# A change to a kernel

A Trainium2 kernel in raw Bass. Each change is traced through the code before it is run; then its result is given, and at the end why.

## The inputs

From the reference program:

~~~python
D_MODEL = 1024
BATCH = 1
SEQ = 512
DEPTH = 2
DEC_BATCH = 8
DEC_SEQ = 8
PAST_LEN = 512
PAGE_SIZE = 128
N_A_LAYERS = DEPTH // 2
N_B_LAYERS = DEPTH - N_A_LAYERS
HGRN_EXPAND = 128
HGRN_HEADS = D_MODEL // HGRN_EXPAND
HGRN_DK = HGRN_EXPAND
HGRN_DV = D_MODEL // HGRN_HEADS
HGRN_FD = HGRN_HEADS * HGRN_DK
HGRN_CHUNK = 64
FOX_HEAD_DIM = 64
FOX_HEADS = D_MODEL // FOX_HEAD_DIM
FOX_SCALE = FOX_HEAD_DIM ** -0.5
Q_BLOCK = 128
D_FF = ((8 * D_MODEL // 3 + 127) // 128) * 128
CONV_W = 3
EPS = 1e-6
kernel_name = "yoco_hgrn2_fox_convffn_step"
~~~

The reference program's inputs, by name, type and shape:

~~~text
x_prompt: float32 [1, 512, 1024]
x_sample: float32 [8, 8, 1024]
cache_k: float32 [40, 128, 16, 64]
cache_v: float32 [40, 128, 16, 64]
cache_logf: float32 [40, 128, 16]
state_hgrn: float32 [1, 8, 8, 128, 128]
state_conv: float32 [2, 8, 2, 2816]
page_table: int32 [8, 4]
norm_mix: float32 [2, 1024]
norm_ffn: float32 [2, 1024]
hgrn_w_in: float32 [1, 1024, 4096]
hgrn_lb_param: float32 [1, 1024]
hgrn_onorm: float32 [1, 128]
hgrn_w_o: float32 [1, 1024, 1024]
kv_norm: float32 [1024]
w_kvf: float32 [1024, 2064]
fox_b_f: float32 [16]
k_norm: float32 [64]
fox_w_qg: float32 [1, 1024, 2048]
q_norm: float32 [1, 64]
fox_w_o: float32 [1, 1024, 1024]
ffn_w_in: float32 [2, 1024, 5632]
ffn_conv_w: float32 [2, 3, 2816]
ffn_conv_b: float32 [2, 2816]
ffn_w_out: float32 [2, 2816, 1024]
~~~

## The kernel

This version passes the check below. Parts that the changes do not touch are left out, as marked.

~~~python
from contextlib import ExitStack
import concourse.bass as bass
from concourse import mybir
F32 = mybir.dt.float32
F32R = mybir.dt.float32r
BF16 = mybir.dt.bfloat16
U8 = mybir.dt.uint8
I32 = mybir.dt.int32
ALU = mybir.AluOpType
ACT = mybir.ActivationFunctionType
AX = mybir.AxisListType
P = 128
SEQ = 512
NSEQ = 8
DSEQ = 8
NS = NSEQ * DSEQ
T = SEQ + NS
HALF = T // 2
DT = 8
FT = 22
HEADS = 8
FOX = 16
CH = 128
# ... lines 24 to 31 stand in the diff
B_MIX, B_WO0, B_FI0, B_FO0, B_KV, B_QG, B_WO1, B_FI1, B_FO1 = 0, 32, 40, 84, 108, 125, 141, 149, 193
T_MIX, T_WO0, T_FI0, T_FO0, T_KV, T_QG, T_WO1, T_FI1, T_FO1 = 0, 32, 40, 84, 92, 109, 125, 133, 177
N_BLOCKS = 217
C_ID, C_MEAN, C_HEAD, C_PAIR, C_NEG, C_REP, C_SEQ, C_BLK, C_KEEP, C_KEEPC, C_OWN = 0, 128, 256, 384, 512, 640, 768, 776, 784, 1360, 1936
N_CONST = 1938
G_MIX, G_FFN, G_KV, G_ON, G_K, G_Q, G_BF, G_CW, G_CB = 0, 16, 32, 40, 41, 42, 43, 44, 44 + 2 * 3 * FT
N_GAIN = G_CB + 2 * FT
# ... lines 39 to 48 left out
def wait(eng, sem, value):
    if isinstance(value, int) and value <= 0:
        return
    eng.wait_ge(sem, value)
def build(nc, d):
    ctx = ExitStack()
    with ctx:
        def sb(name, shape, dt=F32):
            return ctx.enter_context(nc.sbuf_tensor(name, shape, dt))
        def sem(name):
            return ctx.enter_context(nc.semaphore(name))
# ... lines 60 to 68 left out
        gains = sb("gains", [P, N_GAIN])
# ... lines 70 to 72 left out
        eps = sb("eps", [P, 1])
        base = (nc.sbuf_base + 63) // 64 * 64
        end = nc.sbuf_usable_end
        class Region:
            def __init__(self, tag, offset=base):
                self.tag, self.at = tag, offset
            def __call__(self, name, shape, dt=F32, size=4):
                n = size
                for s in shape[1:]:
                    n *= s
                t = nc.alloc_sbuf_tensor_at(f"{self.tag}_{name}", shape, dt, offset=self.at)
                self.at += (n + 63) // 64 * 64
                assert self.at <= end, (self.tag, name, self.at, end)
                return t
        mx = Region("mix")
        oh = mx("oh", [P, DT, T], F32R)
# ... lines 89 to 104 stand in the diff
        S = mx("S", [P, NCH, P])
        S0 = mx("S0", [P, NSEQ, P]); S1 = mx("S1", [P, NSEQ, P])
        orr = mx("orr", [P, T]); og = mx("og", [P, T])
        osq = og
# ... lines 109 to 111 left out
        UW = 2 + SEQ + NSEQ * (2 + DSEQ)
# ... lines 113 to 116 left out
        kv = Region("kv")
# ... lines 118 to 151 left out
        cc = rms
# ... lines 153 to 159 left out
        acc = ctx.enter_context(nc.psum_tensor("acc", [P, 2, 2, 512], F32))
        aux = ctx.enter_context(nc.psum_tensor("aux", [P, 4, 512], F32))
        def S_ps(k):
            return acc[:, 0, k]
        T_ps, O_ps, D_ps, O2_ps, U_ps = acc[:, 1, 0], acc[:, 1, 1], aux[:, 0:2], aux[:, 2], aux[:, 3]
        w_in = [sem(f"w_in{i}") for i in range(RAW)]
        hi_done, lo_done, block_done, evac = sem("hi_done"), sem("lo_done"), sem("block_done"), sem("evac")
        ld_const, ld_gain, ld_mask = sem("ld_const"), sem("ld_gain"), sem("ld_mask")
        ld_h = [sem(f"ld_h{i}") for i in range(DT)]
# ... lines 169 to 181 stand in the diff
        st_in, ubuf_ok, u_ok, c0_ok, c2_ok, sil_ok, silr_ok, prod_ok, gh_ok, glo_ok, cst_ok = [sem(n) for n in (
            "st_in", "ubuf_ok", "u_ok", "c0_ok", "c2_ok", "sil_ok", "silr_ok", "prod_ok", "gh_ok", "glo_ok", "cst_ok")]
        out_cst = sem("out_cst")
        h_ok, taking = sem("h_ok"), sem("taking")
        ld_kv, pg_in, cl_in, fx_ok, fb_ok, fe_t, flf_ok, c16_ok, f_out, c_scan, rep_ps, c_ok, c_dram = [sem(n) for n in (
            "ld_kv", "pg_in", "cl_in", "fx_ok", "fb_ok", "fe_t", "flf_ok", "c16_ok", "f_out", "c_scan", "rep_ps", "c_ok", "c_dram")]
        gq_ok, kr_ok, ksq_ok, km_ps, kln_ok, krk_ok, kn_ok, v2_ok, v2_ps, vt_ok = [sem(n) for n in (
            "gq_ok", "kr_ok", "ksq_ok", "km_ps", "kln_ok", "krk_ok", "kn_ok", "v2_ok", "v2_ps", "vt_ok")]
        k_out, v_out = [sem("k_out0"), sem("k_out1")], [sem("v_out0"), sem("v_out1")]
        gx_ok, gx_t, gx_ls, gt_ok = [sem(n) for n in ("gx_ok", "gx_t", "gx_ls", "gt_ok")]
        cx_in = [sem("cx_in0"), sem("cx_in1")]
        qx_ok, sc_ps, mx_ok, ex_ok, rc_ok, t_ps, pt_ok, pv_ps, ov_ok, u_ps, go_ok, ch_ok, cl_ok = [sem(n) for n in (
            "qx_ok", "sc_ps", "mx_ok", "ex_ok", "rc_ok", "t_ps", "pt_ok", "pv_ps", "ov_ok", "u_ps", "go_ok", "ch_ok", "cl_ok")]
        kd_in, vd_in, kn_in, qb_ok, cc_ok, d_ps, dmx_ok, dex_ok, drc_ok, dpn_ok, dt_ps, dpt_ok, dpv_ps, dgo_ok, zero_ok, og_done, og_ps = [
            sem(n) for n in ("kd_in", "vd_in", "kn_in", "qb_ok", "cc_ok", "d_ps", "dmx_ok", "dex_ok", "drc_ok", "dpn_ok",
                             "dt_ps", "dpt_ok", "dpv_ps", "dgo_ok", "zero_ok", "og_done", "og_ps")]
        ah_ok, al_ok, y_out = sem("ah_ok"), sem("al_ok"), sem("y_out")
        def halves(ap):
            return ap.rearrange("p (a n) -> p a n", a=2)
# ... lines 201 to 206 stand in the diff
                assert step % RAW == 0
                self.b, self.slot, self.lap = b0 + step * i, b0 % RAW, b0 // RAW + (step // RAW) * i
        @block.sync
        def _(sp):
            sp.dma_start(h[:, 0, :], d["x"][0]).then_inc(ld_h[0], 16)
            sp.dma_start(gains[:], d["gains"]).then_inc(ld_gain, 16)
            def load(pos, src, width=1024):
                wait(sp, lo_done, pos.b - RAW + 1)
                sp.dma_start(w_raw[:, pos.slot, 0:width], src).then_inc(w_in[pos.slot], 16)
# ... lines 216 to 219 left out
            for m in range(1, DT):
                sp.dma_start(h[:, m, :], d["x"][m]).then_inc(ld_h[m], 16)
                if m == 4:
                    load(Pos(1), d["w_mix"][1])
            sp.dma_start(ident[:], d["consts"][:, C_ID:C_ID + P]).then_inc(ld_const, 16)
            sp.dma_start(mean_all[:], d["consts"][:, C_MEAN:C_MEAN + P]).then_inc(ld_const, 16)
# ... lines 226 to 232 stand in the diff
                mixer(t, 0, t)
            def plain(b0, n, w):
                with sp.Fori(0, n // 4) as i:
                    for j in range(4):
                        load(Pos(b0 + j, i, 4), row_of(w, 4 * i + j))
            def ffn(layer, b_in, b_out):
                plain(b_in, 2 * FT, d[f"w_fi{layer}"])
                with sp.Fori(0, 2) as i:
# ... lines 241 to 248 left out
            sp.wait_ge(block_done, B_KV)
            sp.wait_ge(out_cst, 16)
            sp.dma_start(pg[:], d["pages"]).then_inc(pg_in, 16)
            for dst, src in ((pair_mean[:], d["consts"][:, C_PAIR:C_PAIR + P]),
# ... lines 253 to 255 left out
                sp.dma_start(dst, src).then_inc(ld_kv, 16)
            sp.wait_ge(pg_in, 16)
# ... lines 258 to 268 left out
            def pages(n):
                at = [page(n, j) for j in range(PAGES)]
# ... lines 271 to 297 left out
        def _(act):
# ... lines 299 to 303 left out
            def square(n, m):
                if m == 0:
                    wait(act, norm_ps, n // DT)
                    nc.scalar.activation(ssq[:], h[:, 0, :], ACT.Square).then_inc(sq_done, 1)
                else:
                    wait(act, ssq_done, n)
                    nc.scalar.activation(sq[:], tile_of(h, m), ACT.Square).then_inc(sq_done, 1)
            def gain_hi(dst, m, g):
                nc.scalar.activation(tile_of(dst, m), tile_of(h, m), ACT.Copy, scale=col_of(gains, g + m)).then_inc(x_hi, 1)
            def stats(n):
                act.wait_ge(norm_ps, n + 1)
                nc.scalar.activation(halves(sq[:]), aux[:, 0:2, 0:HALF], ACT.Ln, bias=eps[:, 0:1]).then_inc(ln_done, 1)
                act.wait_ge(ln_done, n + 1)
                nc.scalar.activation(rms[:], sq[:], ACT.Exp, scale=-0.5).then_inc(rms_done, 1)
            def softlog(src, dst, ready, done, n, *used):
                for s in used:
                    wait(act, s, n)
                act.wait_ge(ready, n + 1)
                nc.scalar.activation(dst[:], src[:], ACT.Abs).then_inc(done, 1)
                act.wait_ge(done, 3 * n + 1)
# ... lines 324 to 393 stand in the diff
                if g is not None:
                    gain_hi(xh, m, g)
            nc.scalar.preload_act_table_set("natural_log_exp_and_others")
            act.wait_ge(setup, 1)
            act.wait_ge(ld_gain, 16)
            for m in range(DT):
# ... lines 400 to 404 left out
                nc.scalar.activation((ssq, sq, rms)[m and 2 - m % 2][:], h[:, m, :], ACT.Square).then_inc(sq_done, 1)
                if m == 6:
                    hi(Pos(1))
            stats(0)
            def stage0():
# ... lines 410 to 417 stand in the diff
                nc.scalar.activation(ql[:], ql[:], ACT.Exp).then_inc(q_sig, 1)
            stage0()
# ... lines 420 to 425 left out
            def ffn(layer, b_in, b_out, g_next, n_norm, h_base, s_base):
# ... lines 427 to 434 left out
                def pair(k, i):
# ... lines 436 to 439 left out
                    for dst, src in ((a_[:, 0:SEQ], u[:, 2:2 + SEQ]),
                                     (a_[:, SEQ:T].rearrange("p (n t) -> p n t", n=NSEQ),
                                      u[:, 2 + SEQ:UW].rearrange("p (n t) -> p n t", n=NSEQ)[:, :, 2:])):
                        nc.scalar.activation(dst, src, ACT.Identity, scale=col_of(gains, cw + 2 * FT + f),
                                             bias=col_of(gains, G_CB + FT * layer + f)).then_inc(c0_ok, 1)
# ... lines 445 to 588 left out
        def _(dve):
            def lo(pos, width=1024):
                dve.wait_ge(hi_done, pos.b + 1)
                nc.vector.tensor_tensor(w_lo[:, pos.slot % SPL, 0:width], w_raw[:, pos.slot, 0:width],
                                        w_hi[:, pos.slot % SPL, 0:width].bitcast(F32), ALU.subtract).then_inc(lo_done, 1)
            def gain_lo(dst, src_hi, m, g, n):
                dve.wait_ge(x_hi, n + 1)
                nc.vector.scalar_tensor_tensor(out=tile_of(dst, m), in0=tile_of(h, m), scalar=col_of(gains, g + m),
                                               in1=tile_of(src_hi, m).bitcast(F32), op0=ALU.mult, op1=ALU.subtract)\
                    .then_inc(x_lo, 1)
            def scaled(dst, b, tp, done):
                dve.wait_ge(block_done, b + 1)
                nc.vector.tensor_tensor(halves(dst), acc[:, tp, :, 0:HALF], halves(rms[:]), ALU.mult).then_inc(done, 1)
            def logsig(x, l, ready, done, n):
# ... lines 603 to 633 stand in the diff
                def new_state(c):
                    dve.wait_ge(s1_ps, 2 * td + c + 1)
                    dve.wait_ge(s0_mul, td + 1)
                    s1 = S1[:, 4 * c:4 * c + 4]
                    nc.vector.tensor_tensor(s1, s1, aux[:, 2, :].rearrange("p (n v) -> p n v", n=4), ALU.add)\
                        .then_inc(s1_ok, 1)
                if front and not (isinstance(t, int) and t == 0):
                    lo(Pos(1, t, 4))
                if rec:
                    wait(dve, gate_ok, hd)
# ... lines 644 to 679 stand in the diff
                if front:
                    wait(dve, k_ok, t)
                    scaled(fr[:], b0, 0, fr_ok)
                    dve.wait_ge(fr_ok, t + 1)
# ... lines 684 to 749 stand in the diff
            for m in range(DT):
                gain_lo(xl, xh, m, G_MIX, m)
                if m == 0:
                    lo(Pos(0))
                if m == 6:
                    lo(Pos(1))
# ... lines 756 to 763 stand in the diff
            with dve.Fori(1, 4) as i:
                mixer(2 * i, 0, True, True, True)
# ... lines 766 to 768 left out
            def add_h(m, b, tp, n_h):
                dve.wait_ge(block_done, b + 1)
                nc.vector.tensor_tensor(halves(tile_of(h, m)), halves(tile_of(h, m)), acc[:, tp, :, 0:HALF], ALU.add)\
# ... lines 772 to 774 left out
            def ffn(layer, b_in, b_out, g_next, n_norm, h_base, x_base, t_in, t_out):
# ... lines 776 to 785 left out
                def pair(k, i):
# ... lines 787 to 804 left out
                    at = a_[:, SEQ:T].rearrange("p (n t) -> p n t", n=NSEQ)
# ... lines 806 to 916 left out
            def att(k, i, cur, prev):
                def mx(x):
                    n = 8 * i + x
                    w = P * (x % 4 + 1)
                    dve.wait_ge(sc_ps, n + 1)
                    nc.vector.sem_inc(taking, 1)
                    s = S_ps(x % 2)[:, 0:w]
                    nc.vector.tensor_tensor_reduce(out=s, in0=s, in1=NC[:, k, x // 4, 0:w], scale=-1.0, scalar=3.0e38,
                                                   op0=ALU.add, op1=ALU.min, accum_out=nm[:, x:x + 1]).then_inc(mx_ok, 1)
# ... lines 926 to 1009 left out
        def _(pool):
            def add_square(n, src=sq):
                pool.wait_ge(sq_done, n + 1)
                nc.gpsimd.tensor_tensor(ssq[:], ssq[:], src[:], ALU.add).then_inc(ssq_done, 1)
# ... lines 1014 to 1021 left out
            def mixer(t, par, front, rec, tail):
                hd, td = t - 1, t - 2
                if rec and tail:
                    pool.wait_ge(ld_const, 80)
                    pool.wait_ge(s0_mul, td + 1)
                    pool.wait_ge(o_ps, td + 1)
                    pool.dma_start(S0[:].rearrange("p n v -> p (n v)"), row_of(d["s0"], hd)).then_inc(s0_in, 16)
                if rec:
                    pool.wait_ge(g_sig, hd + 1)
                    wait(pool, ogg_ok, hd)
                    nc.gpsimd.tensor_tensor(gate[:], gr[:], gl[:], ALU.mult).then_inc(gate_ok, 1)
                if front:
                    pool.wait_ge(lf_ok, t + 1)
                    nc.gpsimd.tensor_tensor(kd0[:], fl[:], fr[:], ALU.subtract).then_inc(kd0_ok, 1)
                if tail:
                    pool.wait_ge(s_step, 4 * td + 4)
                    pool.dma_start(row_of(d["hgrn_p"], td), S[:, NCH - 1]).then_inc(s_out, 16)
                    pool.wait_ge(ld_const, 80)
                    pool.wait_ge(s1_ok, 2 * td + 2)
# ... lines 1041 to 1049 stand in the diff
                    nc.gpsimd.tensor_tensor(q_[:, par], qr[:], ql[:], ALU.mult).then_inc(q_ok, 1)
                if rec:
                    pool.wait_ge(v_ok, 2 * hd + 2)
                    wait(pool, s1_ps, 2 * hd)
                    nc.gpsimd.tensor_tensor(Vb[0:NS], Vs[:].unsqueeze(1).to_broadcast([NS, NSEQ, P]),
                                            blk[0:NS, :].unsqueeze(2).to_broadcast([NS, NSEQ, P]), ALU.mult).then_inc(vb_ok, 1)
            pool.dma_start(S0[:].rearrange("p n v -> p (n v)"), d["s0"][0]).then_inc(s0_in, 16)
# ... lines 1057 to 1164 left out
        def _(pe):
            def gemm(pos, tile, tp, kts, rh, rl, first=True, last=True, wait_x=None, mid=None):
# ... lines 1167 to 1170 left out
                for j, kt in enumerate(kts):
                    if wait_x is not None:
                        pe.wait_ge(wait_x[0], wait_x[1] + kt + 1)
                    for n, (W, X) in enumerate(((w_hi, rl), (w_lo, rh), (w_hi, rh))):
                        for hf in range(2):
                            mm = nc.tensor.matmul(acc[:, tp, hf, 0:HALF], W[:, sp_, 128 * j:128 * j + 128],
# ... lines 1177 to 1179 left out
                    if mid is not None and j in mid:
                        mid[j]()
                mm.then_inc(block_done, 1)
            def norm(n, n_ssq):
                pe.wait_ge(ssq_done, n_ssq)
                for hf in range(2):
                    mm = nc.tensor.matmul(aux[:, hf, 0:HALF], mean_all[:], ssq[:, HALF * hf:HALF * hf + HALF],
# ... lines 1187 to 1210 stand in the diff
                    nc.tensor.transpose(aux[:, 3, CH * c:CH * c + CH], src[:, CH * c:CH * c + CH], ident[:])
                return nc.tensor.transpose(aux[0:NS, 2, 0:P], src[:, SEQ:T], ident[:])
            def mixer(t, par, front, rec, tail):
                hd, rp, td = t - 1, 1 - par, t - 2
                def turn_v():
                    pe.wait_ge(vT_ok, hd + 1)
                    wait(pe, orr_ok, hd)
# ... lines 1218 to 1229 stand in the diff
                        mm = nc.tensor.matmul(aux[:, 3, CH * c:CH * c + CH], kT[:, c], V[:, c], start=True, stop=True)
# ... lines 1231 to 1265 stand in the diff
                            step()
                for k, mid in enumerate(quarters):
                    if front:
                        gemm(Pos(k, t, 4), 4 * t + k, k % 2, range(DT), xh, xl,
                             mid={j: (lambda steps=steps: run(steps)) for j, steps in mid.items()})
# ... lines 1271 to 1278 stand in the diff
            norm(0, DT)
            for k in range(2, 4):
                gemm(Pos(k), k, k % 2, range(DT), xh, xl)
# ... lines 1282 to 1309 left out
            def key_mean(n):
                pe.wait_ge(ksq_ok, n + 1)
                for hf in range(2):
                    mm = nc.tensor.matmul(aux[:, hf, 0:HALF], pair_mean[:], sq[:, HALF * hf:HALF * hf + HALF], start=True, stop=True)
                mm.then_inc(km_ps, 1)
            def turn_v(k, n):
# ... lines 1316 to 1349 left out
            def att(k, i, cur, prev):
# ... lines 1351 to 1358 left out
                def turn_p(x):
# ... lines 1360 to 1362 left out
                    for j in range(tb + 1):
                        mm = nc.tensor.transpose(T_ps[:, P * j:P * j + P], Pr[:, x % 2, P * j:P * j + P], ident[:])
                    mm.then_inc(t_ps, 1)
                def pv(x):
# ... lines 1367 to 1369 left out
                    for j in range(tb + 1):
                        at = P * i if x >= 0 else P * (i - 1)
                        mm = nc.tensor.matmul(O_ps[:, 0:P], PT[:, x % 2, j, :], Vt[:, j, bass.ds(at, P)],
# ... lines 1373 to 1392 left out
                def sample_out(j):
# ... lines 1394 to 1397 left out
                    for g in range(4):
                        r, c = slice(32 * g, 32 * g + 32), slice(256 * g, 256 * g + 256)
                        v = Vd[:, j, c] if j < PAGES else Vst[:, c]
                        mm = nc.tensor.matmul(O2_ps[r, 0:256], PTd[:, j, r], v, start=(j == 0), stop=(j == PAGES),
                                              tile_position=(0, 32 * g))
# ... lines 1403 to 1423 left out
                if prev:
# ... lines 1425 to 1429 left out
                    for j in range(NCH):
                        mm = nc.tensor.transpose(U_ps[:, P * j:P * j + P], OT[:, j, :], ident[:])
# ... lines 1432 to 1459 left out
            pe.wait_ge(ld_mask, 48)
# ... lines 1461 to 1470 left out
def consts():
# ... lines 1472 to 1474 left out
    c[:, C_ID:C_ID + P] = np.eye(P)
# ... lines 1476 to 1481 left out
    c[:, C_SEQ:C_SEQ + 8] = (i[:, None] // 16 == i[None, :8])
    c[0:NS, C_BLK:C_BLK + 8] = (i[:NS, None] // 8 == i[None, :8])
# ... lines 1484 to 1493 stand in the diff
    import numpy as np
    import concourse.bacc as bacc
    from concourse.bass_utils import run_bass_kernel_spmd
    v = {k: np.asarray(a) for k, a in inputs.items()}
    def blocks(w):
        k, n = w.shape
        return w.reshape(k // P, P, n // P, P).transpose(2, 1, 0, 3).reshape(n // P, P, k)
    def vec(a):
        return a.reshape(-1, P).T
# ... lines 1503 to 1507 left out
    gains = np.zeros((P, N_GAIN), np.float32)
# ... lines 1509 to 1512 left out
    gains[:, G_K] = np.tile(v["k_norm"], 2)
    gains[:, G_Q] = np.tile(v["q_norm"][0], 2)
    gains[0:FOX, G_BF] = v["fox_b_f"]
    gains[:, G_CW:G_CB] = vec(v["ffn_conv_w"])
    gains[:, G_CB:] = vec(v["ffn_conv_b"])
    cc, masks = consts()
    wkv = v["w_kvf"]
    wl = np.zeros((wkv.shape[0], P), np.float32)
    wl[:, 0:FOX] = wkv[:, 2048:]
# ... lines 1522 to 1528 stand in the diff
        "s0": v["state_hgrn"][0].transpose(1, 2, 0, 3).reshape(HEADS, P, NSEQ * P),
        "conv_in": v["state_conv"].reshape(2, NSEQ, 2, FT, P).transpose(0, 4, 3, 1, 2).reshape(2, P, FT * 16),
        "pages": v["page_table"].reshape(1, -1),
        "cache_k": v["cache_k"].reshape(n_phys, P, 8, P).transpose(0, 3, 2, 1).reshape(n_phys, P, 8 * P),
        "cache_v": v["cache_v"].reshape(n_phys, P, 8 * P),
# ... lines 1534 to 1548 left out
    outs = {"y": (DT, P, T), "k_out": (DT, P, T), "v_out": (DT, P, T), "f_out": (FOX, T), "hgrn_p": (HEADS, P, P),
# ... lines 1550 to 1572 left out
~~~

## The check

Each version is built for the chip and then run in the instruction-level simulator with its race detector on. The run must end, and the outputs must be finite and agree with the reference within bounds. A version can fail by a data race, a semaphore race, a deadlock, NaN or inf, wrong values, a read of memory that it has not written, or a refusal by the build. The simulator fills memory that was never written with NaN and refuses most reads of bytes that still belong to an earlier tile.

## Change 1, to the kernel above

~~~diff
--- before.py
+++ after.py
@@ -24,8 +24,7 @@
 NCH = SEQ // CH
 PAGES = 4
 EPS = 1e-6
-LEVELS = [64, 32, 16, 8, 4, 2, 1]
-SAMPLE_GRAM = {3: 0, 5: 5, 6: 6, 7: 7}
+LEVELS = [1, 2, 4, 8, 16]
 RAW = 4
 SPL = 2
 FO_K = [list(range(0, 8)), list(range(8, 16)), list(range(16, FT))]
@@ -89,16 +88,16 @@
         ol = mx("ol", [P, DT, T], F32R)
         keep = mx("keep", [P, T])
         mean_head = mx("mean_head", [P, P])
-        masks = mx("masks", [P, 8, P], U8, 1)
+        masks = mx("masks", [P, 6, 32], U8, 1); masks32 = mx("masks32", [P, 6 * 32])
         blk = mx("blk", [P, 8])
         fr = mx("fr", [P, T]); fl = mx("fl", [P, T])
         qr = mx("qr", [P, T]); ql = mx("ql", [P, T])
         gr = mx("gr", [P, T]); gl = mx("gl", [P, T]); gate = mx("gate", [P, T])
         kd0 = fr
-        b_ = mx("b", [P, 2, T]); k_ = mx("k", [P, 2, T]); q_ = mx("q", [P, 2, T])
+        fd = mx("fd", [P, 2, T]); k_ = mx("k", [P, 2, T]); q_ = mx("q", [P, 2, T])
         vT = mx("vT", [P, T])
-        eb = mx("eb", [P, T]); qd = mx("qd", [P, T]); kd = mx("kd", [P, T])
-        E = mx("E", [P, 2, T]); Z = mx("Z", [P, 2, T])
+        qd = mx("qd", [P, 2, T]); dk = mx("dk", [P, 564])
+        Ad = mx("Ad", [P, NCH + 1, 32])
         A = mx("A", [P, NCH, P]); As = mx("As", [NS, NS])
         V = mx("V", [P, NCH, P]); Vs = mx("Vs", [NS, P]); Vb = mx("Vb", [P, NSEQ, P])
         kT = mx("kT", [P, NCH, P]); kTs = mx("kTs", [P, P])
@@ -169,13 +168,12 @@
         x_hi, x_lo, sq_done, ssq_done = sem("x_hi"), sem("x_lo"), sem("sq_done"), sem("ssq_done")
         norm_ps, ln_done, rms_done = sem("norm_ps"), sem("ln_done"), sem("rms_done")
         setup = sem("setup")
-        fr_ok, f_t, lf_ok, b_ok, kd0_ok, k_ok = [sem(n) for n in ("fr_ok", "f_t", "lf_ok", "b_ok", "kd0_ok", "k_ok")]
+        fr_ok, f_t, lf_ok, fd_ok, kd0_ok, k_ok = [sem(n) for n in ("fr_ok", "f_t", "lf_ok", "fd_ok", "kd0_ok", "k_ok")]
         qr_ok, q_t, ql_ok, q_sig, q_ok = [sem(n) for n in ("qr_ok", "q_t", "ql_ok", "q_sig", "q_ok")]
         gr_ok, g_t, gl_ok, g_sig, gate_ok = [sem(n) for n in ("gr_ok", "g_t", "gl_ok", "g_sig", "gate_ok")]
         vT_ok = sem("vT_ok")
-        kdd_ok, kde_ok, eb_ok, kd_ok, qd_ok = [sem(n) for n in ("kdd_ok", "kde_ok", "eb_ok", "kd_ok", "qd_ok")]
         vT_ps, v_ok, vb_ok, kT_ps, kT_ok = [sem(n) for n in ("vT_ps", "v_ok", "vb_ok", "kT_ps", "kT_ok")]
-        diff_ok, exp_ok, z_ok, gram_ps, gram_used = [sem(n) for n in ("diff_ok", "exp_ok", "z_ok", "gram_ps", "gram_used")]
+        dk_ok, z_ok, gram_ps, gram_used, a_ok = [sem(n) for n in ("dk_ok", "z_ok", "gram_ps", "gram_used", "a_ok")]
         ds_ps, s_step, o_ps, osq_ok, on_ps, oln_ok, orr_ok, og_ok, ogg_ok, oh_ok, ol_ok = [sem(n) for n in (
             "ds_ps", "s_step", "o_ps", "osq_ok", "on_ps", "oln_ok", "orr_ok", "og_ok", "ogg_ok", "oh_ok", "ol_ok")]
         s0_in, s0_mul, s1_ps, s1_ok, s1_out, s_out = [sem(n) for n in ("s0_in", "s0_mul", "s1_ps", "s1_ok", "s1_out", "s_out")]
@@ -201,6 +199,10 @@
         def level(ap, m):
             w = T if m <= 4 else SEQ
             return ap[:, 0:w].rearrange("p (n two m) -> p n two m", two=2, m=m)
+        DK_AT = {1: 0, 2: 0, 4: 288, 8: 432, 16: 504, 32: 536, 64: 552, 128: 560}
+        def decay(par, m):
+            n = (T if m <= 8 else SEQ) // m
+            return fd[:, par, :] if m == 1 else dk[:, DK_AT[m]:DK_AT[m] + n]
         block = ctx.enter_context(nc.Block())
         class Pos:
             def __init__(self, b0, i=0, step=0):
@@ -226,7 +228,7 @@
             sp.dma_start(mean_head[:], d["consts"][:, C_HEAD:C_HEAD + P]).then_inc(ld_const, 16)
             sp.dma_start(blk[:], d["consts"][:, C_BLK:C_BLK + 8]).then_inc(ld_const, 16)
             sp.dma_start(keep[:], d["consts"][:, C_KEEP:C_KEEP + T]).then_inc(ld_const, 16)
-            sp.dma_start(Z[:].rearrange("p a n -> p (a n)")[:, 0:8 * P], d["masks"]).then_inc(ld_mask, 16)
+            sp.dma_start(masks32[:], d["masks"]).then_inc(ld_mask, 16)
             for j in range(2, 4):
                 load(Pos(j), d["w_mix"][j])
             with sp.Fori(1, HEADS) as t:
@@ -324,70 +326,55 @@
                 nc.scalar.activation(dst[:], dst[:], ACT.Exp, scale=-1.0).then_inc(done, 1)
                 act.wait_ge(done, 3 * n + 2)
                 nc.scalar.activation(dst[:], dst[:], ACT.Ln, bias=1.0).then_inc(done, 1)
-            def rec_exp(hd, j):
-                w = T if LEVELS[j] <= 4 else SEQ
-                act.wait_ge(diff_ok, 7 * hd + j + 1)
-                nc.scalar.activation(E[:, j % 2, 0:w], E[:, j % 2, 0:w], ACT.Exp).then_inc(exp_ok, 1)
+            def forget(t, par):
+                act.wait_ge(lf_ok, t + 1)
+                wait(act, z_ok, 8 * (t - 1))
+                nc.scalar.activation(fd[:, par, :], fl[:], ACT.Exp).then_inc(fd_ok, 1)
+                act.wait_ge(kd0_ok, t + 1)
+                wait(act, kT_ps, t - 1)
+                nc.scalar.activation(k_[:, par, :], kd0[:], ACT.Exp).then_inc(k_ok, 1)
             def mixer(t, par, front, rec, tail):
                 hd, td = t - 1, t - 2
                 if front:
                     hi(Pos(1, t, 4))
                 if rec:
                     softlog(gr, gl, gr_ok, g_t, hd, gate_ok)
-                    act.wait_ge(b_ok, hd + 1)
-                    wait(act, s_step, 4 * hd)
-                    wait(act, s0_mul, hd)
-                    nc.scalar.activation(eb[:], b_[:, 1 - par, :], ACT.Exp).then_inc(eb_ok, 1)
-                    act.wait_ge(kdd_ok, hd + 1)
-                    nc.scalar.activation(kd[:], kd[:], ACT.Exp).then_inc(kde_ok, 1)
-                    rec_exp(hd, 0)
                 if tail:
                     act.wait_ge(o_ps, td + 1)
                     nc.scalar.activation(osq[:, 0:SEQ], aux[:, 0, :], ACT.Square).then_inc(osq_ok, 1)
-                    nc.scalar.activation(osq[:, SEQ:T], aux[:, 1, 0:NS], ACT.Square).then_inc(osq_ok, 1)
+                    nc.scalar.activation(osq[:, SEQ:T], aux[:, 2, 0:NS], ACT.Square).then_inc(osq_ok, 1)
                 if rec:
-                    rec_exp(hd, 1)
                     act.wait_ge(gl_ok, hd + 1)
                     nc.scalar.activation(gl[:], gl[:], ACT.Exp).then_inc(g_sig, 1)
                 if tail:
                     act.wait_ge(on_ps, td + 1)
                     nc.scalar.activation(orr[:, 0:SEQ], aux[:, 3, :], ACT.Ln, bias=eps[:, 0:1]).then_inc(oln_ok, 1)
-                    nc.scalar.activation(orr[:, SEQ:T], aux[:, 1, 64:64 + NS], ACT.Ln, bias=eps[:, 0:1]).then_inc(oln_ok, 1)
+                    nc.scalar.activation(orr[:, SEQ:T], aux[:, 2, 64:64 + NS], ACT.Ln, bias=eps[:, 0:1]).then_inc(oln_ok, 1)
                     act.wait_ge(oln_ok, 2 * td + 2)
                     nc.scalar.activation(orr[:], orr[:], ACT.Exp, scale=-0.5).then_inc(orr_ok, 1)
                 if front:
                     hi(Pos(2, t, 4))
-                    softlog(fr, fl, fr_ok, f_t, t, b_ok, kd0_ok)
+                    softlog(fr, fl, fr_ok, f_t, t, kd0_ok)
                 if tail:
                     act.wait_ge(ogg_ok, td + 1)
                     nc.scalar.activation(tile_of(oh, td), og[:], ACT.Copy).then_inc(oh_ok, 1)
-                if rec:
-                    rec_exp(hd, 2)
                 if front:
-                    act.wait_ge(kd0_ok, t + 1)
-                    nc.scalar.activation(k_[:, par, :], kd0[:], ACT.Exp).then_inc(k_ok, 1)
+                    forget(t, par)
                 if rec:
                     act.wait_ge(vT_ps, hd + 1)
                     nc.scalar.activation(V[:], aux[:, 3, :].rearrange("p (c s) -> p c s", c=NCH), ACT.Copy).then_inc(v_ok, 1)
                     nc.scalar.activation(Vs[:], aux[0:NS, 2, 0:P], ACT.Copy).then_inc(v_ok, 1)
                 if front:
                     hi(Pos(3, t, 4))
+                    softlog(qr, ql, qr_ok, q_t, t, q_ok)
                 if rec:
-                    rec_exp(hd, 3)
                     act.wait_ge(kT_ps, hd + 1)
                     nc.scalar.activation(kT[:], aux[:, 3, :].rearrange("p (c s) -> p c s", c=NCH), ACT.Copy).then_inc(kT_ok, 1)
                     nc.scalar.activation(kTs[0:NS, :], aux[0:NS, 2, 0:P], ACT.Copy).then_inc(kT_ok, 1)
                 if front:
-                    softlog(qr, ql, qr_ok, q_t, t, q_ok)
-                if rec:
-                    rec_exp(hd, 4)
-                if front:
                     hi(Pos(4, t, 4))
                     act.wait_ge(ql_ok, t + 1)
                     nc.scalar.activation(ql[:], ql[:], ACT.Exp).then_inc(q_sig, 1)
-                if rec:
-                    rec_exp(hd, 5)
-                    rec_exp(hd, 6)
             def out_tile(m, n_h, n_x, n_s, g):
                 act.wait_ge(h_ok, n_h)
                 square(n_s, m)
@@ -410,8 +397,7 @@
                 hi(Pos(2))
                 softlog(fr, fl, fr_ok, f_t, 0)
                 hi(Pos(3))
-                act.wait_ge(kd0_ok, 1)
-                nc.scalar.activation(k_[:, 0, :], kd0[:], ACT.Exp).then_inc(k_ok, 1)
+                forget(0, 0)
                 softlog(qr, ql, qr_ok, q_t, 0)
                 hi(Pos(4))
                 act.wait_ge(ql_ok, 1)
@@ -603,31 +589,52 @@
                 dve.wait_ge(ready, 3 * n + 3)
                 nc.vector.scalar_tensor_tensor(out=l[:], in0=x[:], scalar=0.0, in1=l[:], op0=ALU.min, op1=ALU.subtract)\
                     .then_inc(done, 1)
-            def diff(hd, rp, j):
-                m = LEVELS[j]
-                bv, ev = level(b_[:, rp], m), level(E[:, j % 2], m)
-                mid = bv[:, :, 0, m - 1:m]
-                n = bv.shape[1]
-                wait(dve, z_ok, 7 * hd + j - 1)
-                nc.vector.tensor_tensor(ev[:, :, 1, :], bv[:, :, 1, :], mid.to_broadcast([P, n, m]), ALU.subtract)
-                nc.vector.tensor_tensor(ev[:, :, 0, :], mid.to_broadcast([P, n, m]), bv[:, :, 0, :], ALU.subtract)\
-                    .then_inc(diff_ok, 1)
-            def zed(hd, rp, j):
-                m = LEVELS[j]
-                kv, qv = level(k_[:, rp], m), level(q_[:, rp], m)
-                ev, zv = level(E[:, j % 2], m), level(Z[:, j % 2], m)
-                dve.wait_ge(exp_ok, 7 * hd + j + 1)
-                nc.vector.tensor_tensor(zv[:, :, 1, :], qv[:, :, 1, :], ev[:, :, 1, :], ALU.mult)
-                nc.vector.tensor_tensor(zv[:, :, 0, :], kv[:, :, 0, :], ev[:, :, 0, :], ALU.mult).then_inc(z_ok, 1)
+            def grow(hd, rp, j):
+                m = 1 << j
+                kv, qv = level(k_[:, rp], m), level(qd[:, rp], m)
+                n = kv.shape[1]
+                dm_ = decay(rp, m)[:, 0:2 * n].rearrange("p (n two) -> p n two", two=2)
+                dve.wait_ge(z_ok, 8 * hd + j + 1)
+                wait(dve, dk_ok, 7 * hd + j)
+                if j == 0:
+                    dve.wait_ge(fd_ok, hd + 1)
+                nc.vector.tensor_tensor(kv[:, :, 0, :], kv[:, :, 0, :], dm_[:, :, 1:2].to_broadcast([P, n, m]), ALU.mult)
+                nc.vector.tensor_tensor(qv[:, :, 1, :], qv[:, :, 1, :], dm_[:, :, 0:1].to_broadcast([P, n, m]), ALU.mult)\
+                    .then_inc(z_ok, 1)
+                if m == 4:
+                    wait(dve, s0_mul, hd)
+                if m == 64:
+                    wait(dve, s_step, 4 * hd)
+                nc.vector.tensor_tensor(decay(rp, 2 * m).rearrange("p (n one) -> p n one", one=1)[:, 0:n],
+                                        dm_[:, :, 0:1], dm_[:, :, 1:2], ALU.mult).then_inc(dk_ok, 1)
             def take(hd, g):
                 wait(dve, gram_used, 8 * hd + g)
-                dve.wait_ge(gram_ps, 8 * hd + g + 1)
+                dve.wait_ge(gram_ps, 8 * hd + max(g + 1, 2))
                 nc.vector.sem_inc(taking, 1)
-                mk = masks[:, g:g + 1, :]
-                if g in SAMPLE_GRAM:
-                    nc.vector.copy_predicated(As[:], masks[0:NS, SAMPLE_GRAM[g], 0:NS], aux[0:NS, 2, P - NS:P])
-                nc.vector.copy_predicated(A[:], mk.to_broadcast([P, NCH, P]),
-                                          aux[:, g % 2, :].rearrange("p (c s) -> p c s", c=NCH)).then_inc(gram_used, 1)
+                if g < 6:
+                    n = NCH + (g < 4)
+                    at = 160 if g == 1 else 0
+                    nc.vector.copy_predicated(Ad[:, 0:n, :], masks[:, g:g + 1, :].to_broadcast([P, n, 32]),
+                                              aux[:, 1, at:at + 32 * n].rearrange("p (c s) -> p c s", c=n)).then_inc(gram_used, 1)
+                elif g == 6:
+                    for x in (0, 2):
+                        r = slice(32 * x, 32 * x + 32)
+                        tc = nc.vector.tensor_copy(A[r, :, 32 * x + 32:32 * x + 64],
+                                                   aux[r, 1, 0:P].rearrange("p (c s) -> p c s", c=NCH))
+                    tc.then_inc(gram_used, 1)
+                else:
+                    nc.vector.tensor_copy(A[0:64, :, 64:128], aux[0:64, 1, 0:256].rearrange("p (c s) -> p c s", c=NCH))\
+                        .then_inc(gram_used, 1)
+            def diagonal_blocks(hd):
+                dve.wait_ge(gram_used, 8 * hd + 6)
+                wait(dve, o_ps, hd)
+                for x in range(4):
+                    r = slice(32 * x, 32 * x + 32)
+                    nc.vector.tensor_copy(A[r, :, r], Ad[r, 0:NCH, :])
+                for x in range(2):
+                    r = slice(32 * x, 32 * x + 32)
+                    tc = nc.vector.tensor_copy(As[r, r], Ad[r, NCH, :])
+                tc.then_inc(a_ok, 1)
             def mixer(t, par, front, rec, tail):
                 hd, rp, td = t - 1, 1 - par, t - 2
                 b0 = 4 * t
@@ -644,36 +651,25 @@
                     scaled(gr[:], b0 - 1, 1, gr_ok)
                     dve.wait_ge(gr_ok, hd + 1)
                     nc.vector.sem_inc(evac, 1)
-                    pb = b_[:, rp, 0:SEQ].rearrange("p (c s) -> p c s", c=NCH)
-                    sbv = b_[:, rp, SEQ:T].rearrange("p (c s) -> p c s", c=NSEQ)
-                    wait(dve, kT_ps, hd)
-                    nc.vector.tensor_tensor(kd[:, 0:SEQ].rearrange("p (c s) -> p c s", c=NCH),
-                                            pb[:, :, CH - 1:CH].to_broadcast([P, NCH, CH]), pb, ALU.subtract)
-                    nc.vector.tensor_tensor(kd[:, SEQ:T].rearrange("p (c s) -> p c s", c=NSEQ),
-                                            sbv[:, :, DSEQ - 1:DSEQ].to_broadcast([P, NSEQ, DSEQ]), sbv, ALU.subtract)\
-                        .then_inc(kdd_ok, 1)
-                    diff(hd, rp, 0)
-                    diff(hd, rp, 1)
+                    dve.wait_ge(q_ok, hd + 1)
+                    dve.wait_ge(fd_ok, hd + 1)
+                    nc.vector.tensor_tensor(qd[:, rp], q_[:, rp], fd[:, rp], ALU.mult).then_inc(z_ok, 1)
                     logsig(gr, gl, g_t, gl_ok, hd)
-                    dve.wait_ge(kde_ok, hd + 1)
-                    nc.vector.tensor_tensor(kd[:], kd[:], k_[:, rp], ALU.mult).then_inc(kd_ok, 1)
-                    dve.wait_ge(q_ok, hd + 1)
-                    zed(hd, rp, 0)
-                if tail:
-                    new_state(0)
                 if rec:
-                    dve.wait_ge(eb_ok, hd + 1)
-                    wait(dve, o_ps, hd)
-                    nc.vector.tensor_tensor(qd[:], q_[:, rp], eb[:], ALU.mult).then_inc(qd_ok, 1)
-                    zed(hd, rp, 1)
-                    diff(hd, rp, 2)
+                    take(hd, 0)
+                    take(hd, 1)
+                    grow(hd, rp, 0)
                 if tail:
                     dve.wait_ge(orr_ok, td + 1)
                     g = gains[:, G_ON:G_ON + 1]
                     nc.vector.scalar_tensor_tensor(out=og[:, 0:SEQ], in0=aux[:, 0, :], scalar=g, in1=orr[:, 0:SEQ],
                                                    op0=ALU.mult, op1=ALU.mult).then_inc(og_ok, 1)
-                    nc.vector.scalar_tensor_tensor(out=og[:, SEQ:T], in0=aux[:, 1, 0:NS], scalar=g, in1=orr[:, SEQ:T],
+                    nc.vector.scalar_tensor_tensor(out=og[:, SEQ:T], in0=aux[:, 2, 0:NS], scalar=g, in1=orr[:, SEQ:T],
                                                    op0=ALU.mult, op1=ALU.mult).then_inc(og_ok, 1)
+                if rec:
+                    take(hd, 2)
+                    grow(hd, rp, 1)
+                if tail:
                     dve.wait_ge(og_ok, 2 * td + 2)
                     dve.wait_ge(gate_ok, td + 1)
                     nc.vector.tensor_tensor(og[:], og[:], gate[:], ALU.mult).then_inc(ogg_ok, 1)
@@ -684,66 +680,60 @@
                     nc.vector.sem_inc(evac, 1)
                     lo(Pos(2, t, 4))
                 if tail:
-                    new_state(1)
                     dve.wait_ge(oh_ok, td + 1)
                     nc.vector.tensor_tensor(tile_of(ol, td), og[:], tile_of(oh, td).bitcast(F32), ALU.subtract)\
                         .then_inc(ol_ok, 1)
                 if rec:
-                    take(hd, 0)
+                    take(hd, 3)
+                    grow(hd, rp, 2)
+                if tail:
+                    new_state(0)
                 if front:
+                    wait(dve, fd_ok, t)
                     logsig(fr, fl, f_t, lf_ok, t)
-                    dve.wait_ge(lf_ok, t + 1)
-                    nc.vector.tensor_tensor_scan(b_[:, par, :], keep[:], fl[:], 0.0, ALU.mult, ALU.add).then_inc(b_ok, 1)
                 if rec:
-                    take(hd, 1)
-                    zed(hd, rp, 2)
-                    diff(hd, rp, 3)
+                    take(hd, 4)
+                    grow(hd, rp, 3)
                 if front:
                     wait(dve, q_ok, t)
                     scaled(qr[:], b0 + 1, 1, qr_ok)
                     dve.wait_ge(qr_ok, t + 1)
                     nc.vector.sem_inc(evac, 1)
+                if tail:
+                    new_state(1)
                 if rec:
-                    take(hd, 2)
+                    take(hd, 5)
+                    grow(hd, rp, 4)
+                    diagonal_blocks(hd)
                 if front:
                     lo(Pos(3, t, 4))
-                if rec:
-                    zed(hd, rp, 3)
-                    diff(hd, rp, 4)
-                    take(hd, 3)
-                if front:
                     logsig(qr, ql, q_t, ql_ok, t)
                 if rec:
-                    zed(hd, rp, 4)
-                    diff(hd, rp, 5)
+                    take(hd, 6)
+                    grow(hd, rp, 5)
+                    take(hd, 7)
+                    grow(hd, rp, 6)
                 if front:
                     wait(dve, vT_ps, t)
                     scaled(vT[:], b0 + 2, 0, vT_ok)
                     dve.wait_ge(vT_ok, t + 1)
                     nc.vector.sem_inc(evac, 1)
-                if rec:
-                    take(hd, 4)
-                    zed(hd, rp, 5)
-                    diff(hd, rp, 6)
-                if front:
                     lo(Pos(4, t, 4))
                 if rec:
-                    take(hd, 5)
-                    zed(hd, rp, 6)
-                    take(hd, 6)
                     dve.wait_ge(ds_ps, hd + 1)
                     wait(dve, s_out, 16 * hd)
+                    dve.wait_ge(dk_ok, 7 * hd + 7)
                     dv = aux[:, 3, :].rearrange("p (c v) -> p c v", c=NCH)
                     nc.vector.tensor_copy(S[:, 0], dv[:, 0]).then_inc(s_step, 1)
                     for c in range(1, NCH):
                         dve.wait_ge(s_step, 4 * hd + c)
                         nc.vector.scalar_tensor_tensor(out=S[:, c], in0=S[:, c - 1],
-                                                       scalar=eb[:, CH * c + CH - 1:CH * c + CH],
+                                                       scalar=decay(rp, CH)[:, c:c + 1],
                                                        in1=dv[:, c], op0=ALU.mult, op1=ALU.add).then_inc(s_step, 1)
-                    take(hd, 7)
             nc.vector.memset(eps[:], EPS).then_inc(setup, 1)
             nc.vector.memset(A[:], 0.0)
             nc.vector.memset(As[:], 0.0)
+            nc.vector.memset(Ad[:], 0.0)
             nc.vector.memset(kTs[NS:P, :], 0.0)
             nc.vector.memset(Vb[NS:P], 0.0)
             dve.wait_ge(ld_gain, 16)
@@ -756,8 +746,7 @@
             dve.wait_ge(rms_done, 1)
             dve.wait_ge(ld_const, 80)
             dve.wait_ge(ld_mask, 16)
-            nc.vector.tensor_copy(masks[:].rearrange("p a n -> p (a n)"), Z[:].rearrange("p a n -> p (a n)")[:, 0:8 * P])\
-                .then_inc(setup, 1)
+            nc.vector.tensor_copy(masks[:].rearrange("p a n -> p (a n)"), masks32[:]).then_inc(setup, 1)
             dve.wait_ge(setup, 2)
             mixer(0, 0, True, False, False)
             mixer(1, 1, True, True, False)
@@ -1041,9 +1030,9 @@
                     pool.dma_start(row_of(d["hgrn_s"], td), S1[:].rearrange("p n v -> p (n v)")).then_inc(s1_out, 16)
                 if rec:
                     pool.wait_ge(s0_in, 16 * hd + 16)
-                    pool.wait_ge(eb_ok, hd + 1)
+                    pool.wait_ge(dk_ok, 7 * hd + 3)
                     wait(pool, s1_out, 16 * hd)
-                    e = eb[:, SEQ:T].rearrange("p (n t) -> p n t", n=NSEQ)[:, :, DSEQ - 1:DSEQ]
+                    e = decay(1 - par, DSEQ)[:, SEQ // DSEQ:T // DSEQ].rearrange("p (n one) -> p n one", one=1)
                     nc.gpsimd.tensor_tensor(S1[:], S0[:], e.to_broadcast([P, NSEQ, P]), ALU.mult).then_inc(s0_mul, 1)
                 if front:
                     pool.wait_ge(q_sig, t + 1)
@@ -1187,24 +1176,27 @@
                                           start=True, stop=True)
                 mm.then_inc(norm_ps, 1)
             def gram(hd, rp, g):
+                pe.wait_ge(z_ok, 8 * hd + max(g, 1))
                 if g == 0:
                     pe.wait_ge(k_ok, hd + 1)
                     pe.wait_ge(q_ok, hd + 1)
-                    lhs, rhs = k_[:, rp], q_[:, rp]
+                wait(pe, gram_used, 8 * hd + (0 if g == 1 else g))
+                lhs, rhs = k_[:, rp], q_[:, rp] if g == 0 else qd[:, rp]
+                if g < 6:
+                    at = 160 if g == 1 else 0
+                    for c in range(NCH + (g < 4)):
+                        for x in range(4):
+                            r, s = slice(32 * x, 32 * x + 32), CH * c + 32 * (x if c < NCH else x % 2)
+                            mm = nc.tensor.matmul(aux[r, 1, at + 32 * c:at + 32 * c + 32], lhs[:, s:s + 32], rhs[:, s:s + 32],
+                                                  start=True, stop=True, tile_position=(0, 32 * x))
                 else:
-                    pe.wait_ge(z_ok, 7 * hd + g)
-                    lhs = rhs = Z[:, (g - 1) % 2]
-                wait(pe, gram_used, 8 * hd + g - 1)
-                for c in range(NCH):
-                    mm = nc.tensor.matmul(aux[:, g % 2, CH * c:CH * c + CH], lhs[:, CH * c:CH * c + CH],
-                                          rhs[:, CH * c:CH * c + CH], start=True, stop=True)
-                if g in SAMPLE_GRAM:
-                    if g == 3:
-                        pe.wait_ge(kT_ok, 2 * hd + 2)
-                        lhs, rhs = k_[:, rp], q_[:, rp]
-                    elif g > 5:
-                        pe.wait_ge(gram_used, 8 * hd + g)
-                    mm = nc.tensor.matmul(aux[0:NS, 2, 0:P], lhs[:, SEQ:T], rhs[:, T - P:T], start=True, stop=True)
+                    m = 32 * (g - 5)
+                    for c in range(NCH):
+                        for x in ((0, 2) if g == 6 else (0, 1)):
+                            r, s = slice(32 * x, 32 * x + 32), CH * c + 32 * x
+                            q = CH * c + (s % CH // m) * m + m
+                            mm = nc.tensor.matmul(aux[r, 1, m * c:m * c + m], lhs[:, s:s + 32], rhs[:, q:q + m],
+                                                  start=True, stop=True, tile_position=(0, 32 * x))
                 mm.then_inc(gram_ps, 1)
             def turn(src):
                 for c in range(NCH):
@@ -1218,12 +1210,12 @@
                     wait(pe, s1_ok, 2 * hd)
                     turn(vT).then_inc(vT_ps, 1)
                 def turn_k():
-                    pe.wait_ge(kd_ok, hd + 1)
+                    pe.wait_ge(z_ok, 8 * hd + 8)
                     pe.wait_ge(v_ok, 2 * hd + 2)
-                    turn(kd).then_inc(kT_ps, 1)
-                def gram_0():
-                    wait(pe, og_ok, 2 * hd)
+                    turn(k_[:, rp]).then_inc(kT_ps, 1)
+                def grams_01():
                     gram(hd, rp, 0)
+                    gram(hd, rp, 1)
                 def ds():
                     pe.wait_ge(kT_ok, 2 * hd + 2)
                     for c in range(NCH):
@@ -1231,35 +1223,38 @@
                     mm.then_inc(ds_ps, 1)
                 def outs():
                     pe.wait_ge(gram_used, 8 * td + 8)
+                    pe.wait_ge(a_ok, td + 1)
                     pe.wait_ge(s_step, 4 * td + 3)
                     pe.wait_ge(s0_in, 16 * td + 16)
-                    pe.wait_ge(qd_ok, td + 1)
+                    pe.wait_ge(z_ok, 8 * td + 8)
+                    wait(pe, og_ok, 2 * td)
                     for c in range(NCH):
                         o = aux[:, 0, CH * c:CH * c + CH]
                         nc.tensor.matmul(o, V[:, c], A[:, c], start=True, stop=(c == 0))
                         if c:
-                            nc.tensor.matmul(o, S[:, c - 1], qd[:, CH * c:CH * c + CH], start=False, stop=True)
-                    o = aux[:, 1, 0:NS]
+                            nc.tensor.matmul(o, S[:, c - 1], qd[:, par, CH * c:CH * c + CH], start=False, stop=True)
+                    o = aux[:, 2, 0:NS]
                     for n in range(NSEQ):
-                        nc.tensor.matmul(o[:, DSEQ * n:DSEQ * n + DSEQ], S0[:, n], qd[:, SEQ + DSEQ * n:SEQ + DSEQ * (n + 1)],
+                        nc.tensor.matmul(o[:, DSEQ * n:DSEQ * n + DSEQ], S0[:, n], qd[:, par, SEQ + DSEQ * n:SEQ + DSEQ * (n + 1)],
                                          start=(n == 0), stop=False)
                     nc.tensor.matmul(o, Vs[:], As[:], start=False, stop=True).then_inc(o_ps, 1)
                 def state(c):
                     pe.wait_ge(vb_ok, td + 1)
+                    pe.wait_ge(og_ok, 2 * td + 2)
                     wait(pe, s1_ok, 2 * td + c) if c else None
                     nc.tensor.matmul(aux[:, 2, :], kTs[:], Vb[:, 4 * c:4 * c + 4, :], start=True, stop=True).then_inc(s1_ps, 1)
                 def onorm():
                     pe.wait_ge(s_step, 4 * td + 4)
                     pe.wait_ge(osq_ok, 2 * td + 2)
                     nc.tensor.matmul(aux[:, 3, :], mean_head[:], osq[:, 0:SEQ], start=True, stop=True)
-                    nc.tensor.matmul(aux[:, 1, 64:64 + NS], mean_head[:], osq[:, SEQ:T], start=True, stop=True).then_inc(on_ps, 1)
+                    nc.tensor.matmul(aux[:, 2, 64:64 + NS], mean_head[:], osq[:, SEQ:T], start=True, stop=True).then_inc(on_ps, 1)
                 quarters = (
-                    {1: [(tail, outs), (tail, lambda: state(0))], 5: [(tail, onorm)]},
-                    {0: [(tail, lambda: state(1))], 3: [(rec, gram_0)], 6: [(rec, lambda: gram(hd, rp, 1))]},
-                    {0: [(rec, turn_v)], 2: [(rec, lambda: gram(hd, rp, 2))], 5: [(rec, turn_k)],
-                     7: [(rec, lambda: gram(hd, rp, 3))]},
-                    {1: [(rec, lambda: gram(hd, rp, 4))], 3: [(rec, ds)], 4: [(rec, lambda: gram(hd, rp, 5))],
-                     6: [(rec, lambda: gram(hd, rp, 6))]})
+                    {1: [(tail, outs)], 3: [(rec, grams_01)], 5: [(tail, onorm)], 7: [(rec, lambda: gram(hd, rp, 2))]},
+                    {1: [(tail, lambda: state(0))], 2: [(rec, lambda: gram(hd, rp, 3))], 5: [(rec, lambda: gram(hd, rp, 4))],
+                     6: [(tail, lambda: state(1))]},
+                    {0: [(rec, lambda: gram(hd, rp, 5))], 2: [(rec, turn_v)], 3: [(rec, lambda: gram(hd, rp, 6))],
+                     6: [(rec, lambda: gram(hd, rp, 7))]},
+                    {1: [(rec, turn_k)], 4: [(rec, ds)]})
                 def run(steps):
                     for on, step in steps:
                         if on:
@@ -1271,8 +1266,6 @@
                     else:
                         for steps in mid.values():
                             run(steps)
-                if rec:
-                    gram(hd, rp, 7)
             gemm(Pos(0), 0, 0, range(DT), xh, xl, wait_x=(x_lo, 0))
             gemm(Pos(1), 1, 1, range(DT), xh, xl)
             pe.wait_ge(ld_const, 80)
@@ -1484,10 +1477,10 @@
     t = np.arange(T)
     c[:, C_KEEP:C_KEEP + T] = np.where(t < SEQ, t % CH != 0, t % DSEQ != 0)
     c[:, C_KEEPC:C_KEEPC + T] = np.where(t < SEQ, t != 0, t % DSEQ != 0)
-    m = np.zeros((P, 8, P), np.float32)
-    m[:, 0] = np.eye(P)
+    m = np.zeros((P, 6, 32), np.float32)
+    s, q = i[:, None] % 32, i[None, :32]
+    m[:, 0] = s == q
     for j, w in enumerate(LEVELS):
-        s, q = i[:, None], i[None, :]
         m[:, j + 1] = (s // (2 * w) == q // (2 * w)) & (s % (2 * w) < w) & (q % (2 * w) >= w)
     return c, m
 def kernel(**inputs):
@@ -1522,7 +1515,7 @@
     wk, wv = blocks(wkv[:, 0:1024]), blocks(wkv[:, 1024:2048])
     qg = blocks(v["fox_w_qg"][0])
     arrays = {
-        "x": x, "gains": gains, "consts": cc, "masks": masks.reshape(P, 8 * P),
+        "x": x, "gains": gains, "consts": cc, "masks": masks.reshape(P, 6 * 32),
         "w_mix": w_mix, "w_o0": blocks(v["hgrn_w_o"][0]), "w_o1": blocks(v["fox_w_o"][0]),
         "w_kv": np.concatenate([blocks(wl)] + [w[p:p + 1] for p in range(8) for w in (wk, wv)]),
         "w_qg": np.concatenate([qg[8 * j + p:8 * j + p + 1] for p in range(8) for j in (0, 1)]),
~~~

### Trace

1. The hunks, in order.
- `LEVELS` becomes [1, 2, 4, 8, 16]; `SAMPLE_GRAM` goes.
- Buffers: `b_`, `eb`, `kd`, `E`, `Z` go; `fd` [P,2,T], `qd` [P,2,T], `dk` [P,564], `Ad` [P,5,32], `masks` [P,6,32] and `masks32` come.
- Semaphores: `fd_ok`, `dk_ok`, `a_ok` come; the b, kd, eb, qd, diff and exp ones go.
- `decay` gives views of `fd` or `dk`; sync loads `masks32`.
- ScalarE: `forget` writes `fd` and `k_`; the sample output moves to aux bank 2.
- VectorE: `grow`, `take`, `diagonal_blocks`, and a new `mixer` order.
- Pool: the state factor comes from `dk`.
- TensorE: the grams are 32-wide column tiles in bank 1, with new `outs`, `state`, `onorm` and quarters. The host masks are 6 x 32.

2. Does `dk` overlap itself or run out? Sizes by m: 2 gives 288 at 0, 4 gives 144 at 288, 8 gives 72 at 432, 16 gives 32 at 504, 32 gives 16 at 536, 64 gives 8 at 552, 128 gives 4 at 560. The end is 564, equal to the buffer. In `grow`, m=4 has `level` width T, so n=72, reading 144 factors and writing 72. At m=8, n=32 reads 64 of the 72 and writes 32. At m=64, n=4 reads 8 and writes 4. Every read is of a written column.

3. Is the arithmetic right? Before `grow` 0, `qd = q*f` and `k` is plain. Gram 1 (s even, q odd) gives k_s q_q f_q, as needed. `grow` scales the first half of k by the second half's decay and the second half of qd by the first half's. Thus k decays to its block end and qd from its block start. After m=64, k serves the chunk state and qd the carried state. Samples stop after m=4, at 8 tokens, equal to `DSEQ`. Gram 0 uses plain k and q: the conditional in `lhs, rhs = ...` binds to the second item only.

4. Counts of `z_ok`: the qd product gives 8hd+1 and `grow` j gives 8hd+j+2, ending at 8hd+8. Gram g waits for 8hd+max(g,1): gram 2 follows `grow` 0 and gram 7 follows `grow` 5. Could `grow` overwrite k under a gram? `grow(0)` follows `take(hd, 1)`, which waits for `gram_ps` 8hd+2. `grow(6)` follows `take(hd, 7)`. Each gram has finished. `dk_ok` adds 7 per head; `grow` j waits for 7hd+j, so each factor is complete before its read.

5. Bank 1: gram 0 fills columns 0-159 and gram 1 160-319. Gram 1 waits only for `gram_used` 8hd; can it write while `take(0)` reads the bank? `max(g + 1, 2)` makes `take(0)` wait for both grams. Later grams wait for `gram_used` 8hd+g, so no collision arises. Column tiles write disjoint quadrants, which the Trainium skill's PSUM page allows within one bank. Every product has `start=True, stop=True`, so a cleared written-bit loses no sum. The position (0, 32x) matches output partition 32x, with K starting at partition 0.

6. Do the grams cover A? Grams 0-5 fill the upper triangles of 32-blocks through `Ad`; its lower parts stay zero from the memset. Gram 6 with x=0 takes q block 1, with x=2 block 3, into `A[r, :, 32x+32:32x+64]`. Gram 7 takes rows 0-63 against columns 64-127: 4 chunks x 64 = 256 columns. For c=4, s=512+32(x%2) yields both sample blocks in quadrants 0 and 1. Grams 0-3 include samples, matching levels 1, 2, 4. The copies start at partitions 0, 32, 64, 96, source and destination alike.

7. Are A and As overwritten while `outs` reads them? `wait(dve, o_ps, hd)` precedes the diagonal copies and takes 6 and 7. `outs` waits for `gram_used` 8td+8 and `a_ok` td+1, covering both parts.

8. Double buffers. `outs` at t reads `qd[:, par]`, written at t-1 as `rp`. The write of `qd[:, rp]` at t needs head t-3's `outs` done; VectorE passed `orr_ok` t-2 in the previous iteration, behind `on_ps`, `osq_ok` and `o_ps`. `forget` overwrites `fd[:, par]` after `z_ok` 8(t-1), all growth of head t-2, and `k_` after `kT_ps` t-1, its last transpose. At t=0 and t=1 these waits vanish with no previous user. At t=2 they are 8 and 1, correct.

9. `fl`: does ScalarE rewrite it with the `b_ok` wait gone? The fd exponential precedes the rewrite; `gl_ok`, waited for earlier in the iteration, follows VectorE's wait on `fd_ok`. Pool's read is covered by `kd0_ok`. For t=0 there is no earlier read.

10. `dk` between heads: `decay(8)` is rewritten after `s0_mul` hd and `decay(128)` after `s_step` 4hd. Pool's wait 7hd+3 is the count after the m=4 product. The S updates wait for 7hd+7 before reading `decay(rp, CH)`.

11. Bank 2: `outs` writes columns 0-63 after the previous `ds` had waited for `kT_ok`, so earlier ScalarE reads are over. `onorm` writes 64-127 after `osq_ok` 2td+2. `state(0)` waits for `og_ok` 2td+2, later than both Ln reads. `turn_v` waits for `s1_ok` 2hd and `turn_k` for `v_ok`. Bank 0 is guarded by `og_ok` 2td.

12. Deadlock trial at a middle t. PE: `outs` (previous-head counts), grams 0/1 (after the qd product), `onorm`, gram 2. VectorE: gl, takes 0/1, grow 0, og, take 2, grow 1, fr. ScalarE gets `gl_ok` before `on_ps`; no cycle.
Quarter 1: `state(0)`, gram 3, gram 4, `state(1)`. VectorE: take 3, grow 2, `new_state(0)`, lf, take 4, grow 3, qr, `new_state(1)`. `state(1)` needs `s1_ok` 2td+1, given before VectorE waits for that quarter's end.
Quarter 2: gram 5 after grow 3, then `turn_v` after `new_state(1)`; ScalarE copies V and splits Pos(3), which VectorE's `lo` needs; grams 6 and 7 follow grows 4 and 5. Quarter 3: `turn_k` after grow 6, kT copies, `ds`, S.
Pool's S factor waits for `dk_ok` 7hd+3 after `s1_ok` 2td+2, and neither waits for that factor of the same head. With t=8 and t=9 the same step order runs without gemms.

13. Masks: the host gives 6 x 32 = 192 columns, the DMA fills all of `masks32`, and the copy waits for `ld_mask` 16 before the first take. s and q modulo 32 suit every level up to 16.

14. Space: the change shrinks the mix region, moving S, S0, S1 and later buffers down. Whether a later region's early write now meets an unfinished read there turns on left-out lines (109-159 and the ffn loads). Nothing printed shows a conflict.

15. Weighing: no fault found in counts, banks, shapes or arithmetic. The riskiest new access is gram 1 beside gram 0 in bank 1, closed by `max(g + 1, 2)`; next is the in-place growth of `k_`, closed by the takes and the `kT_ps` wait in `forget`. The remaining doubt is the shifted overlay. The forecast is a pass.

Verdict before the run: it passes the check (chance of passing: 80 in 100).

### Result

The version passed the check. It also gave the right result on a Trainium2 chip.

## Why change 1 passed

A near version failed with a data race:

~~~text
PsumBankConflict: PSUM bank conflict (core 0): DVE READ(aux) and the earlier PE WRITE(aux) both use PSUM bank 5, partitions 0-31, and nothing orders them: the earlier instruction is PE instruction #255 and engine DVE is only synchronized with PE instructions through #238.
Prior Instruction I-5933 :  PE Matmult out=[dt.float32@aux_set+928:[[2048, 32], [1, 32]]] in=[dt.float32@mix_qd_67_set+512:[[1152, 128], [1, 32]], dt.float32@mix_k_64_set+512:[[1152, 128], [1, 32]]] start_tensor_calc=True stop_tensor_calc=True tile_size=(128, 32) tile_position=(0, 0) 
[cut]
~~~

From that version to this one (the hunks that bear on the fault; 12 others are left out):

~~~diff
--- before.py
+++ after.py
@@ -26,5 +26,4 @@
 EPS = 1e-6
 LEVELS = [1, 2, 4, 8, 16]
-GRAMS, GRAM_AT = 8, 128
 RAW = 4
 SPL = 2
@@ -611,9 +610,9 @@
             def take(hd, g):
                 wait(dve, gram_used, 8 * hd + g)
-                dve.wait_ge(gram_ps, 8 * hd + g + 1)
+                dve.wait_ge(gram_ps, 8 * hd + max(g + 1, 2))
                 nc.vector.sem_inc(taking, 1)
                 if g < 6:
                     n = NCH + (g < 4)
-                    at = GRAM_AT + 160 * (g % 2)
+                    at = 160 if g == 1 else 0
                     nc.vector.copy_predicated(Ad[:, 0:n, :], masks[:, g:g + 1, :].to_broadcast([P, n, 32]),
                                               aux[:, 1, at:at + 32 * n].rearrange("p (c s) -> p c s", c=n)).then_inc(gram_used, 1)
@@ -1181,8 +1181,8 @@
                     pe.wait_ge(k_ok, hd + 1)
                     pe.wait_ge(q_ok, hd + 1)
-                wait(pe, gram_used, 8 * hd + g - 1)
+                wait(pe, gram_used, 8 * hd + (0 if g == 1 else g))
                 lhs, rhs = k_[:, rp], q_[:, rp] if g == 0 else qd[:, rp]
                 if g < 6:
-                    at = GRAM_AT + 160 * (g % 2)
+                    at = 160 if g == 1 else 0
                     for c in range(NCH + (g < 4)):
                         for x in range(4):
@@ -1192,10 +1192,9 @@
                 else:
                     m = 32 * (g - 5)
-                    at = GRAM_AT if g == 6 else 256
                     for c in range(NCH):
                         for x in ((0, 2) if g == 6 else (0, 1)):
                             r, s = slice(32 * x, 32 * x + 32), CH * c + 32 * x
                             q = CH * c + (s % CH // m) * m + m
-                            mm = nc.tensor.matmul(aux[r, 1, at + m * c:at + m * c + m], lhs[:, s:s + 32], rhs[:, q:q + m],
+                            mm = nc.tensor.matmul(aux[r, 1, m * c:m * c + m], lhs[:, s:s + 32], rhs[:, q:q + m],
                                                   start=True, stop=True, tile_position=(0, 32 * x))
                 mm.then_inc(gram_ps, 1)
~~~

The tightest place is aux bank 1. `grams_01` issues grams 0 and 1 back to back, and gram 1 waits only for `gram_used` 8hd, so nothing holds it behind `take(hd, 0)`. What protects it is `dve.wait_ge(gram_ps, 8 * hd + max(g + 1, 2))`: the first take starts only when both grams are complete. From gram 2 on, `8 * hd + (0 if g == 1 else g)` makes each gram wait for every earlier take.

The near version waited for `8 * hd + g + 1`, and its grams for `gram_used` `8 * hd + g - 1`. Its columns were disjoint, but in one bank.

The message fits gram 1. aux+928 is column 416 of aux bank 1, after four acc banks bank 5. 416 is 128 + 160 + 4 * 32: an odd gram, c=4, x=0. That is the 17th matmul of its gram. PE #238 plus 17 is #255, so #238 ends gram 0, whose `gram_ps` VectorE had seen. The reader is likely `take(hd, 0)`; the message is cut before naming it.

The deciding rule comes from the message and the Trainium skill's PSUM page: two engines may not touch one bank and quadrant unordered, even at different columns. The version passed in the simulator and on the chip.

The trace in hindsight. The forecast was right. Step 5 decided it: it asked whether gram 1 could write while `take(0)` reads the bank, and closed this with `max(g + 1, 2)`, the line that the near version lacked. It also has the later waits right, `gram_used` 8hd+g. Recounted: 5 x 32 gives columns 0-159 and 160-319, `dk` ends at 564, and `z_ok` ends at 8hd+8.

Step 14 rested on left-out lines, and step 12 partly, for the calls at t=8 and t=9. The result settles both doubts for this build: neither the shifted overlay nor the drain of the pipeline fails.

To carry over. When several matmul groups are packed into one PSUM bank, check that each VectorE read waits for every group issued before the next guard, and that each later group waits for the last read. Disjoint columns in the same bank and quadrant do not order the engines.
